# A change to a kernel

A Trainium2 kernel in raw Bass. Each change is traced through the code before it is run; then its result is given, and at the end why.

## The inputs

From the reference program:

~~~python
D_MODEL = 1024
BATCH = 1
SEQ = 256
DEPTH = 2
HEAD_DIM = 64
NSA_HEADS = 4
DIFF_HEADS = 4
FOX_HEADS = 8
NSA_WIDTH = NSA_HEADS * HEAD_DIM
DIFF_WIDTH = DIFF_HEADS * HEAD_DIM
FOX_WIDTH = FOX_HEADS * HEAD_DIM
MIX_WIDTH = NSA_WIDTH + DIFF_WIDTH + FOX_WIDTH
NSA_KV_HEADS = 1
NSA_GROUP = NSA_HEADS // NSA_KV_HEADS
NSA_BRANCHES = 3
CMP_BLOCK = 32
CMP_STRIDE = 16
CMP_HIDDEN = 256
SLC_BLOCK = 64
SLC_TOPK = 16
WINDOW = 512
DIFF_QK_DIM = HEAD_DIM // 2
DIFF_V_DIM = HEAD_DIM
D_FF = 2752
PLE_DIM = 256
ROPE_THETA = 10000.0
QUERY_BLOCK = 128
SLC_QUERY_BLOCK = 32
LN_EPS = 1e-5
NEG_BIG = -1e30
DEEPNORM_ALPHA = (2.0 * DEPTH) ** 0.25
DEEPNORM_BETA = (8.0 * DEPTH) ** -0.25
IN_SPLITS = (
    NSA_WIDTH,
    6 * NSA_KV_HEADS * HEAD_DIM,
    NSA_BRANCHES * NSA_HEADS,
    2 * DIFF_HEADS * DIFF_QK_DIM,
    2 * DIFF_HEADS * DIFF_QK_DIM,
    DIFF_HEADS * DIFF_V_DIM,
    FOX_WIDTH, FOX_WIDTH, FOX_WIDTH,
    FOX_HEADS,
)
IN_COLS = sum(IN_SPLITS)
N_MOD = 9
def setup_inputs(seed=0):
    out = dict(first_inputs(seed))
    for name, value in second_inputs(seed + 1).items():
        if name != "x":
            out[name + "_2"] = value
    return out
def setup_inputs(seed=0):
    import zlib
    import numpy as np
    out = dict(_drawn_inputs(seed))
    spreads = {}
    factors = {'fox_b_f': 51.448,
     'nsa_pos_k': 200.0,
     'nsa_pos_v': 200.0,
     'nsa_phi_k1': 28.798,
     'nsa_phi_k2': 28.361,
     'diff_lambda': 5.678,
     'diff_subln_g': 176.418,
     'ple_b_gate': 22.853,
     'conv_pw1_b_2': 8.0,
     'conv_dw_b_2': 6.09,
     'conv_ln_g_2': 3.005,
     'conv_ln_b_2': 8.0,
     'conv_pw2_b_2': 5.129,
     'attn_sink_2': 8.0,
     'nsa_phi_v1': 3.256,
     'nsa_phi_v2': 2.95}
    for name, (base, spread) in spreads.items():
        noise = np.random.default_rng([zlib.crc32(name.encode()), seed]).standard_normal(out[name].shape)
        drawn = base * np.exp(spread * noise) if base else spread * noise
        out[name] = __import__('jax').numpy.asarray(drawn.astype(out[name].dtype))
    for name, factor in factors.items():
        out[name] = (out[name] * factor).astype(out[name].dtype)
    return out
~~~

## The kernel

This version passes the check below. Parts that the changes do not touch are left out, as marked.

~~~python
import math
from contextlib import ExitStack
import numpy as np
import concourse.bass as bass
from concourse import mybir
P = 128
D = 1024
KT = D // P
S = 256
ST = S // P
DEPTH = 2
FF = 2816
FT = FF // P
HALF = P // 2
Q = 512
RING = 11
# ... lines 17 to 45 left out
def columns():
    widths = [("ident", P), ("swap64", P), ("swap32", P), ("swapax", P), ("mean", P), ("row_sel", 12), ("head_half", 2), ("low", P), ("high", P),
# ... lines 48 to 60 left out
def lay_constants(inp):
# ... lines 62 to 76 left out
    put("low", np.where(p[None, :] <= p[:, None], 0.0, NEG))
# ... lines 78 to 125 left out
def stream():
# ... lines 127 to 193 left out
    assert not fills
def fill_batches():
    kinds = ["conv" if kind == "up_half" else "ada" for kind, _, part, *_ in stream()
             if kind in ("ada", "up_half") or kind == "ada_part" and part[1] == 0]
    before = kinds.index("conv")
# ... lines 199 to 201 left out
def raw_quarters():
    return [raw for _, _, _, n, raw in stream() for _ in range(n)]
def lay_weights(inp):
# ... lines 205 to 252 left out
    items = list(stream())
# ... lines 254 to 319 left out
def build(nc, weights, consts, norms, x_in, tokens_in, ctx_in, out, n_quarters):
    place, width = columns()
    RAW = raw_quarters()
    BATCHES = fill_batches()
    quarters = [(kind, part, n) for kind, _, part, size, _ in stream() for n in range(size)]
# ... lines 325 to 333 left out
    with ExitStack() as stack:
# ... lines 335 to 338 left out
        ps = stack.enter_context(nc.psum_tensor("ps", [P, 8, 512], F32))
        raw = sb("raw", [P, RING, Q])
        high = sb("high", [P, RING, Q])
        low = sb("low", [P, RING, Q])
# ... lines 343 to 418 left out
        def q_split(n, low):
            return (zl if low else zh)[:, n, S:512] if n < 4 else h_split[:, low, (n - 4) // 2, (n - 4) % 2 * S:(n - 4) % 2 * S + S]
        def q_pair(n, low):
            return (zl if low else zh)[:, 2 * n:2 * n + 2, S:512] if n < 2 else h_split[:, low, n - 2, :].rearrange("p (a s) -> p a s", a=2)
        def k_split(n, low):
            return (zl if low else zh)[:, 4 + 2 * n:6 + 2 * n, S:512]
# ... lines 425 to 444 left out
        quarter_done = sem("quarter_done")
# ... lines 446 to 494 left out
        qk_high = sem("qk_high")
        qk_low = sem("qk_low")
        masks_ready = sem("masks_ready")
# ... lines 498 to 625 left out
        def _(sp):
            def load(n, source):
                sp.dma_start(raw[:, n, :], source).then_inc(landed[n], 16)
            def slot_free(q, lap=None):
# ... lines 630 to 632 left out
                elif RAW[before]:
                    sp.wait_ge(quarter_done, before + 1 + RING)
                else:
                    n = sum(not a for a in RAW[:before + 1])
# ... lines 637 to 644 left out
            while q < n_quarters:
                laps = 0
                while q + (laps + 1) * RING <= n_quarters and not any(RAW[q - RING + laps * RING:q + laps * RING]):
# ... lines 648 to 662 left out
        class PE:
# ... lines 664 to 691 left out
            def quarter(self, lap=None):
                q, lo = self.q, self.split + 1
                assert not RAW[q]
# ... lines 695 to 697 left out
                return high[:, q % RING, :], low[:, q % RING, :]
            def raw_quarter(self):
                q = self.q
                assert RAW[q]
# ... lines 702 to 870 left out
            def group_with_fill(self, n, a):
# ... lines 872 to 876 left out
                for g in range(2):
                    at = GATE_AT[n, a, g]
                    assert not RAW[at]
                    self.split += 1
                    pe.wait_ge(low_ready, self.split)
                    for i in range(4):
                        k = 4 * a + i
                        w = (high[:, at % RING, i * P:i * P + P], low[:, at % RING, i * P:i * P + P])
# ... lines 885 to 887 left out
                    for i in range(4):
                        f, strip = 4 * g + i, slice(32 * i, 32 * i + 32)
                        assert RAW[parts[f]]
# ... lines 891 to 900 left out
            def stream(self, n, bank=5):
                self.pe.wait_ge(masks_ready, 3)
                for _ in range(n):
                    self.mm(ps[:, bank, :], r(ident_r[:]), r(low_r[:].unsqueeze(1).broadcast_to([P, 4, P])), True, True, skip_group_check=True)
# ... lines 905 to 909 left out
            def post_norm(self, scale, eps, g, b):
# ... lines 911 to 926 left out
                self.stream(4, 0)
            def pre_norm(self, T, n, l):
# ... lines 929 to 940 left out
                else:
                    self.stream(4, 1)
# ... lines 943 to 947 left out
                assert sum(BATCHES[:self.turns]) >= fills_before(l, n)
                self.stream((4 if early else 1) if has_fill(n, l) else 12, 1)
# ... lines 950 to 969 left out
            def mixer(self, l):
# ... lines 971 to 1056 left out
                for t in range(ST):
                    for h in (0, 2, 1, 3):
                        q = slice(64 * (h % 2), 64 * (h % 2) + 64)
                        at = (2 * t + h // 2) * 16
                        m = self.mm(ps[:, 4 + h % 2, at:at + NC], proj[q, T_NQ + h // 2, t * P:t * P + P], kc[q, :], True, True)
                m.then_inc(cmp_scores, 1)
                pe.wait_ge(val_ready, va0 + 2)
                pair(6, 2)
                pe.wait_ge(cmp_probs, seen(cmp_probs))
                for t in range(ST):
                    m = nc.tensor.transpose(ps[:, 7, t * P:t * P + P], sc[:, t, :, :].rearrange("p a b -> p (a b)"), c("ident"))
                m.then_inc(cmp_turned, 1)
                pe.wait_ge(val_ready, seen(val_ready, 4))
                pair(7, 0)
                pair(8, 3)
                pe.wait_ge(cmp_t, seen(cmp_t))
                for t in range(ST):
                    for n in range(2):
                        at = n * S + t * P
                        self.mm(ps[:, 6, at:at + P], vc_diag[:, n * P:n * P + P], pc_t[:, t, :], t == 0 and n == 0, False, skip_group_check=True)
                pe.wait_ge(forget_low, seen(forget_low, 2))
                pe.wait_ge(qk_low, lo0 + 7)
                if l == 0:
                    pe.wait_ge(masks_ready, 3)
                e0, t0, s0, i0 = seen.now(exp_done), seen.now(probs_t_ready), seen.now(probs_scaled), seen.now(in_ready)
                c0, d0, n0 = seen.now(probs_t_copied), seen.now(diff_taken), len(MIXED)
                def scores(n):
                    t, _, _, both = MIXED[n]
                    if n >= 2:
                        pe.wait_ge(exp_done, e0 + 4 * (n - 1))
                    if n == OUT_LAST[1] + 1:
                        pe.wait_ge(qk_low, lo0 + 8)
                    kw = (t + 1) * P
                    own = slice(t * P, t * P + P)
                    for m in range(2):
                        for part, (a, b) in enumerate(((high_at, high_at), (low_at, high_at), (high_at, low_at))):
                            for i, maps in enumerate(both):
                                qt, kt, p0, wd, _, _ = maps[m]
                                rows = slice(p0, p0 + wd)
                                self.mm(ps[:, score_bank(2 * n + i), m * S:m * S + kw], r(a(qt)[rows, 0, own]), r(b(kt)[rows, 0, 0:kw]),
                                        m == 0 and part == 0, False, skip_group_check=True)
                    for i, maps in enumerate(both):
                        for m in range(2):
                            p0, wd, _, fh = maps[m][2:]
                            rows = slice(p0, p0 + wd)
                            if fh is not None:
                                self.mm(ps[:, score_bank(2 * n + i), m * S:m * S + kw], r(pick_r[rows, fh:fh + 1].broadcast_to([64, P])),
                                        r(forget_r[rows, 0:kw]), False, False, skip_group_check=True)
                    for i in range(2):
                        both = ps[:, score_bank(2 * n + i), :].rearrange("p (m k) -> p m k", m=2)[:, :, t * P:kw]
                        self.mm(both, r(ident_r[:]), r(low_r[:].unsqueeze(1).broadcast_to([P, 2, P])), False, True,
                                skip_group_check=True).then_inc(score_ready, 1)
                def turn_probs(n):
                    t = MIXED[n][0]
                    for i in range(2):
                        pe.wait_ge(probs_scaled, s0 + 2 * n + i + 1)
                        if n:
                            pe.wait_ge(probs_t_copied if i else probs_t_ready, (c0 if i else t0) + n)
                        for m in range(2):
                            for kb in range(t + 1):
                                to = (m * (t + 1) + kb) * P
                                o = nc.tensor.transpose(ps[:, 3 + i, to:to + P], probs[:, 2 * (n % 3) + i, m * S + kb * P:m * S + kb * P + P], c("ident"))
                        o.then_inc(turned, 1)
                def outputs(n):
                    t, _, g, both = MIXED[n]
                    first = n == 0 or MIXED[n - 1][2] != g
                    if first and g == 2:
                        pe.wait_ge(rms_out, l + 1)
                    if first and g == 3:
                        pe.wait_ge(in_ready, i0 + 1)
                    pe.wait_ge(probs_t_ready, t0 + n + 1)
                    pe.wait_ge(probs_t_copied, c0 + n + 1)
                    for m in range(2):
                        to = m * S + t * P
                        for kb in range(t + 1):
                            at = (m * (t + 1) + kb) * P
                            for i in range(2):
                                v = both[i][m][4]
                                o = self.mm(ps[64 * i:64 * i + 64, OUT_BANK[g], to:to + P], val[:, kb, v:v + 64], probs_t[:, 2 * (n % 2) + i, at:at + P],
                                            first and g != 1 and m == 0 and kb == 0, n == OUT_LAST[g] and m == 1 and kb == t, skip_group_check=True)
# ... lines 1137 to 1144 stand in the diff
                        outputs(n - 3)
                    if n == OUT_LAST[0] + 6:
                        pe.wait_ge(diff_squared, l + 1)
                        for m in range(2):
                            for t in range(ST):
                                at = m * S + t * P
                                o = self.mm(ps[:, 5, 4 * m + 2 * t:4 * m + 2 * t + 2], diff_sq[:, at:at + P], c("head_half"), m == 0 and t == 0,
                                            m == 1 and t == 1, skip_group_check=True)
                        o.then_inc(rms_ready, 1)
                seen(exp_done, 4 * n0), seen(probs_t_ready, n0), seen(probs_t_copied, n0), seen(probs_scaled, 2 * n0), seen(in_ready, 4), seen(qk_low, 8)
                self.fill(1, 2)
                pe.wait_ge(rms_inverse, l + 1)
                for m in range(2):
                    for t in range(ST):
                        at = m * S + t * P
                        for i in range(2):
                            h = 4 * m + 2 * t + i
                            o = self.mm(ps[64 * i:64 * i + 64, 0, at:at + P], rms[:, h:h + 1].broadcast_to([P, 64]), c("ident"), m == 0 and t == 0,
                                        m == 1 and t == 1, skip_group_check=True)
                o.then_inc(rms_spread, 1)
                def ready(f):
                    if f in (0, KT - 2):
                        pe.wait_ge(in_ready, i0 + (4 if f else 3))
                self.rows_product(KT, lambda f: (zh[:, HEAD_TILES[f], 0:S], zl[:, HEAD_TILES[f], 0:S]), ready)
            def values(self, o, rows):
                for a in range(4):
                    h, lo = self.quarter()
                    for t in rows:
                        for i in range(2):
                            k = 2 * a + i
                            at = 256 * (t - rows[0])
                            m = self.mm3(o[:, at:at + 256], self.z(k, slice(t * P, t * P + P)), (h[:, i * 256:i * 256 + 256], lo[:, i * 256:i * 256 + 256]),
                                         k == 0 and at == 0, k == KT - 1, skip_group_check=True)
                    self.done(m)
            def square_product(self, T, coming=None):
                for d in range(KT):
                    self.tile(y_tile(T, d), T, coming=coming if d == 0 else None)
            def residual(self, T, g):
                pass
            def conv(self):
                pe, seen = self.pe, self.seen
                coming = self.coming_input(512)
                for n in range(KT):
                    for a in range(2):
                        if n >= 2 and a == 0:
                            pe.wait_ge(conv_taken, seen.now(conv_taken) + n - 1)
                        if CONV_FILLS[n][a]:
                            self.group_with_fill(n, a)
                        else:
                            self.group([(ps[:, 2 * (n % 2) + g, :], True) for g in range(2)], 512, coming=coming if n == 0 else None, halves=(a,))
                for _ in range(TAIL_FILLS):
                    self.fill(6, 7)
                pe.wait_ge(conv_taken, seen(conv_taken, KT))
                for k in range(KT):
                    if k == 6:
                        self.turn_rows(7)
                    self.stat(512, 0, z_ready, conv_out, k)
                self.stream(12, 2)
                for k in range(KT):
                    if k % 2 == 0:
                        pe.wait_ge(sq_ready, seen(sq_ready))
                    self.power(512, 1, k)
                self.stream(6, 2)
                self.spread(512, 4)
                self.stream(14, 2)
                coming = self.coming_input(S)
                self.fills_out()
                self.group([(y_tile(512, d), True) for d in range(2)], 512, coming=coming)
                for d in range(2, KT):
                    self.tile(y_tile(512, d), 512)
            def attention(self):
                pe, seen = self.pe, self.seen
                i0 = seen.now(in_ready)
                p0, r0 = seen.now(proj_ready), seen.now(rope_ready)
                seen(in_ready, 2 * KT)
                def swap(n):
                    pe.wait_ge(proj_ready, p0 + n + 3)
                    if n >= 2:
                        pe.wait_ge(rope_ready, r0 + n)
                    self.mm(ps[:, 5 - n % 2, :], c("swapax"), q_at[:, 2 * n:2 * n + 2, :], True, True).then_inc(swapped, 1)
# ... lines 1225 to 1248 left out
                assert self.turns == self.fills
                def late_fill(a):
# ... lines 1251 to 1253 left out
                    for i in range(4):
                        k = 4 * part + i
                        at = self.q + KT * f + k
                        assert RAW[at]
# ... lines 1258 to 1331 left out
        class Act:
# ... lines 1333 to 1345 left out
            def high(self, lap=None):
                q, act = self.s, self.act
                self.s += 1
                if q >= len(RAW) or RAW[q]:
# ... lines 1350 to 1354 left out
                while lap is None and before >= 0 and RAW[before]:
# ... lines 1356 to 1359 left out
            def ahead(self, n=0):
                while self.s < self.q + n + AHEAD:
# ... lines 1362 to 1366 left out
            def split_x(self, T):
# ... lines 1368 to 1378 left out
                if not self.q:
# ... lines 1380 to 1383 left out
                    for dst, src in ((ident_r, "ident"), (low_r, "low"), (high_r, "high")):
                        self.f(r(dst[:]), c(src), ACT.Copy).then_inc(masks_ready, 1)
                    self.f(cs[:, :, 10:12], c("csil").rearrange("p (k c) -> p k c", k=KT), ACT.Silu).then_inc(cs_ready, 1)
            def ffn(self, T, rms=False):
# ... lines 1388 to 1420 left out
                for f in range(2, FT):
# ... lines 1422 to 1425 left out
                    while self.s < self.q + 2 * (f - 1) + AHEAD:
# ... lines 1427 to 1628 left out
            def next_high(self):
                while RAW[self.s]:
# ... lines 1631 to 1764 left out
        class Dve:
# ... lines 1766 to 1788 left out
            def low(self, lap=None):
                q = self.s
                self.s += 1
                if q >= len(RAW) or RAW[q]:
                    return
                self.n += 1
                self.dve.wait_ge(high_ready, self.n if lap is None else lap * (4 * STEPS) + self.n)
                self.tt(r(low[:, q % RING, :]), raw[:, q % RING, :], high[:, q % RING, :], ALU.subtract).then_inc(low_ready, 1)
            def ahead(self, n=0):
                while self.s < self.q + n + AHEAD:
                    self.low()
# ... lines 1800 to 1817 left out
            def ffn(self, T, rms=False):
# ... lines 1819 to 1824 left out
                if not rms:
                    for t in range(FT):
                        n = 2 if t == FT - 1 else 4
                        for _ in range(n):
                            self.low()
# ... lines 1830 to 1839 left out
                else:
                    h = hidden[:].rearrange("p (i j) n -> p i j n", i=LOOPS)
                    with v.Fori(0, LOOPS) as i:
                        for j in range(STEPS):
                            for _ in range(4):
                                self.low(i)
# ... lines 1846 to 1854 left out
                for f in range(2, FT):
# ... lines 1856 to 1861 left out
                    while self.s < self.q + 2 * (f - 1) + AHEAD:
                        self.low()
# ... lines 1864 to 1875 left out
            def take_cols(self, bank):
# ... lines 1877 to 1881 left out
                assert self.taken <= self.fills
# ... lines 1883 to 1976 left out
            def pre_norm(self, T, n, l):
# ... lines 1978 to 1985 left out
                assert self.taken >= fills_before(l, n)
# ... lines 1987 to 2036 left out
            def mixer(self, l):
# ... lines 2038 to 2054 left out
                    nc.vector.tensor_copy(val[:, :, 256 * n:256 * n + 256], ps[:, bank, :].rearrange("p (r m) -> p r m", r=2)).then_inc(val_ready, 1)
                self.used(4)
                v.wait_ge(proj_ready, pr0 + 1)
                raw = proj[:, T_CMP, :]
                for half in range(2):
                    rows = slice(64 * half, 64 * half + 64)
                    a = raw[rows, :]
                    window = bass.AP(a.tensor, a.offset, [list(a.ap[0]), [1, CMP_BLOCK], [CMP_STRIDE, NC]])
                    pos = c(f"pos{l}", rows).unsqueeze(2).broadcast_to([64, CMP_BLOCK, NC])
                    self.tt(block_kv[rows, :, NC * half:NC * half + NC], window, pos, ALU.add).then_inc(blocks_ready, 1)
                self.used(4)
                v.wait_ge(proj_ready, pr0 + 2)
                self.link(self.ts(fl[:, 3, :], proj[0:8, T_FORGET, :], c(f"fox_b{l}", slice(0, 8)), None, ALU.add))
                self.ts(fl[:, 2, :], fl[:, 3, :], 0.0, None, ALU.min).then_inc(forget_in, 1)
                self.q += 4
                self.used(4)
                self.rotate(proj[:, T_KSLC:T_KSLC + 2, :], 4, "nsa")
                self.q += 4
                self.used(4)
                self.rotate(proj[:, T_NQ:T_NQ + 2, :], 5, "nsa")
                v.wait_ge(forget_act, seen(forget_act))
                self.link(self.tt(fl[:, 3, :], fl[:, 1, :], fl[:, 2, :], ALU.subtract))
                nc.vector.tensor_tensor_scan(forget, fl[:, 3, :], fl[:, 3, :], 0.0, ALU.add, ALU.bypass).then_inc(forget_ready, 1)
                v.wait_ge(lam_act, seen(lam_act))
                self.link(self.stt(lam_s[:, 2:3], lam_s[:, 1:2], -lam_init, lam_s[:, 0:1], ALU.add, ALU.subtract))
                self.q += 4
                self.used(4)
                self.rotate(proj[:, T_DQ:T_DQ + 2, :], 4, "diff")
                self.q += 4
                self.used(4)
                values(0, 1)
                self.rotate(proj[:, T_DK:T_DK + 2, :], 5, "diff")
                lows_of(T_KSLC, 1)
                self.used(4)
                values(1, 2)
                lows_of(T_NQ, 2)
                v.wait_ge(hid_ready, seen(hid_ready))
                nc.vector.tensor_copy(hid4[:, :, :, 0:NC], hid[:, :, NC:2 * NC].unsqueeze(2).broadcast_to([P, 2, 4, NC])).then_inc(hid4_ready, 1)
                self.used(4)
                values(2, 3)
                v.wait_ge(forget_high, seen(forget_high, 2))
                for at in (32, 96):
                    self.tt(r(forget_r[at:at + 8, :]), forget, forget_r[0:8, :], ALU.subtract).then_inc(forget_low, 1)
                self.used(2)
                for h in range(4):
                    i = nc.vector.tensor_copy(vc_diag[32 * h:32 * h + 32, 64 * h:64 * h + 64], ps[32 * h:32 * h + 32, 4, 0:64])
                i.then_inc(kc_ready, 1)
                self.used(2)
                nc.vector.tensor_copy(val[:, :, 768:896], ps[:, 0, 0:S].rearrange("p (r m) -> p r m", r=2)).then_inc(val_ready, 1)
                v.wait_ge(kc_swapped, seen(kc_swapped))
                self.link(self.tt(kc_t[:], ps[:, 5, 0:NC], c("kc_sin"), ALU.mult))
                self.link(self.tt(kc[:], kc[:], c("kc_cos"), ALU.mult))
                self.tt(kc[:], kc[:], kc_t[:], ALU.add).then_inc(kc_ready, 1)
                self.used(4)
                foxes(0, 1)
                v.wait_ge(cmp_scores, seen(cmp_scores))
                add = c("cmp_add").rearrange("p (t c) -> p t c", t=ST).unsqueeze(2).broadcast_to([P, ST, 2, NC])
                for i in range(2):
                    src = ps[:, 4 + i, 0:64].rearrange("p (t s c) -> p t s c", t=ST, s=2)[:, :, :, 0:NC]
                    self.link(self.tt(sc[:, :, i:4:2, 0:NC], src, add, ALU.add))
                s3 = sc[:].rearrange("p t h c -> p (t h) c")[:, :, 0:NC]
                self.link(nc.vector.tensor_reduce(cmp_m[:], s3, AX.X, ALU.max))
                self.tt(s3, s3, cmp_m[:].unsqueeze(2).broadcast_to([P, 8, NC]), ALU.subtract).then_inc(cmp_in, 1)
                v.wait_ge(cmp_exp, seen(cmp_exp))
                self.link(nc.vector.tensor_reduce(cmp_s[:], s3, AX.X, ALU.add))
                self.link(nc.vector.reciprocal(cmp_m[:], cmp_s[:]))
                g = gates[:].rearrange("p t (h b) -> p t h b", h=4)
                self.tt(cmp_s[:].rearrange("p (t h) -> p t h", t=ST), cmp_m[:].rearrange("p (t h) -> p t h", t=ST), g[:, :, :, 0], ALU.mult)
                for t in range(ST):
                    mul = c("cmp_mul")[:, t * NC:t * NC + NC].unsqueeze(1).broadcast_to([P, 4, NC])
                    i = self.tt(sc[:, t, :, 0:NC], sc[:, t, :, 0:NC], mul, ALU.mult)
                self.link(i)
                for t in range(ST):
                    i = self.tt(sc[:, t, :, 0:NC], sc[:, t, :, 0:NC], cmp_s[:, 4 * t:4 * t + 4].unsqueeze(2).broadcast_to([P, 4, NC]), ALU.mult)
                i.then_inc(cmp_probs, 1)
                self.used(4)
                foxes(1, 2)
                self.used(4)
                foxes(2, 0)
                self.used(4)
# ... lines 2135 to 2142 stand in the diff
                    t = MIXED[n][0]
                    for i in range(2):
                        j = 2 * n + i
                        v.wait_ge(score_ready, s0 + j + 1)
                        m = nc.vector.tensor_reduce(neg_max[:, j, :], ps[:, score_bank(j), :].rearrange("p (m k) -> p m k", m=2)[:, :, 0:(t + 1) * P],
                                                    AX.X, ALU.max, negate=True)
                    m.then_inc(max_ready, 1)
                def total(n):
                    t, kind, _, _ = MIXED[n]
                    both = coef[:, 2 * n:2 * n + 2, :]
                    v.wait_ge(exp_done, seen(exp_done, 4))
                    m = nc.vector.reciprocal(both, sums[:, 2 * n:2 * n + 2, :])
                    if kind in ("slc", "win"):
                        self.link(m)
                        m = self.tt(both, both, gates[:, t, :].rearrange("p (m i b) -> p i m b", m=2, i=2)[:, :, :, 1 if kind == "slc" else 2], ALU.mult)
                    if kind == "diff1":
                        self.link(m)
                        m = self.ts(both, both, lam_s[:, 2:3], None, ALU.mult)
                    m.then_inc(coef_ready, 1)
                def copy(n):
                    v.wait_ge(turned, t0 + 2 * n + 1)
                    w = 2 * (MIXED[n][0] + 1) * P
                    nc.vector.tensor_copy(probs_t[:, 2 * (n % 2), 0:w], ps[:, 3, 0:w]).then_inc(probs_t_ready, 1)
                def low_out(g):
                    v.wait_ge(heads_ready, h0 + g)
                    at = OUT_TILE[g]
                    self.tt(r(zl[:, at:at + 2, 0:S]), out_tiles(g), zh[:, at:at + 2, 0:S], ALU.subtract).then_inc(in_ready, 1)
                def rms_of():
                    v.wait_ge(rms_ready, seen(rms_ready))
                    nc.vector.tensor_copy(rms[:], ps[:, 5, 0:8]).then_inc(rms_out, 1)
                for n in range(n0 + 4):
                    if n < n0:
                        maxima(n)
                    if 1 <= n <= n0:
# ... lines 2177 to 2182 stand in the diff
                        low_out(OUT_LAST.index(n - 4))
# ... lines 2184 to 2189 stand in the diff
                v.wait_ge(heads_ready, h0 + 4)
                self.tt(r(zl[:, 2:4, 0:S]), diff_z.rearrange("p (k s) -> p k s", k=2), zh[:, 2:4, 0:S], ALU.subtract).then_inc(in_ready, 1)
                seen(score_ready, 2 * n0), seen(turned, 2 * n0), seen(heads_ready, 4), seen(out_ready, 4)
                for _ in range(3):
                    self.used(4)
                self.ahead(4)
                self.q += 4
            def last_product(self):
                self.by_tile, self.paired = True, False
            def residual(self, T, g):
                v, seen = self.dve, self.seen
                assert self.taken >= GROUPS * (self.residuals // 3) + 2 * g + 2
                self.residuals += 1
                for k, h, cols in pieces(T):
                    if h == 0 and (T == 512 or k % 2 == 0):
                        self.y_wait(T, k if T == 512 else k + 1)
                    self.stt(x[:, k, cols], y_tile(T, k)[:, cols], mods[:, g, k, h:h + 1], x[:, k, cols], ALU.mult, ALU.add).then_inc(res_ready, 1)
                v.wait_ge(res_ready, seen(res_ready, KT * T // S))
            def conv(self):
                v, seen = self.dve, self.seen
                for n in range(KT):
                    nc.vector.memset(conv_in[:, n, :, 0:PAD], 0.0)
                    i = nc.vector.memset(conv_in[:, n, :, PAD + S:], 0.0)
                self.link(i)
                w = c("conv_w").rearrange("p (k t) -> p k t", k=KT)
                def gate(n):
                    v.wait_ge(sig_ready, seen(sig_ready))
                    self.stt(conv_in[:, n, :, PAD:PAD + S], ps[:, 2 * (n % 2), :].rearrange("p (a s) -> p a s", a=2), c("pw1_b")[:, n:n + 1],
                             gated[:, n % 2, :].rearrange("p (a s) -> p a s", a=2), ALU.add, ALU.mult).then_inc(conv_taken, 1)
                    v.wait_ge(conv_taken, seen(conv_taken))
                def phase(n):
                    for a in range(2):
                        for _ in range(CONV_FILLS[n][a]):
                            self.filled()
                        self.q += 2
                    self.n += sum(not raw for raw in RAW[self.s:self.q])
                    self.s = max(self.s, self.q)
                def next_gate(n):
                    v.wait_ge(quarter_done, self.q + RING)
                    gate(n)
                    if n < KT - 1:
                        phase(n + 1)
                phase(0)
                next_gate(0)
                for n in range(KT):
                    acc = ps[:, 4 + n % 2, :].rearrange("p (a s) -> p a s", a=2)
                    part = conv_out[:, n, :].rearrange("p (a s) -> p a s", a=2)
                    first = SIDES[n]
                    if n == 0:
                        self.link(self.ts(acc, conv_in[:, n, :, 0:S], w[:, n, 0:1], c("conv_b")[:, n:n + 1], ALU.mult, ALU.add))
                        first = 1
                    else:
                        v.wait_ge(side_added, side_before[n] + SIDES[n])
                    for t in range(first, TAPS):
                        last = t == TAPS - 1
                        i = self.stt(part if last else acc, conv_in[:, n, :, t:t + S], w[:, n, t:t + 1], part if n and t == first else acc, ALU.mult, ALU.add)
                        if last:
                            i.then_inc(z_ready, 1)
                        else:
                            self.link(i)
                        if n == 0 and t == PAD:
                            next_gate(1)
                        if n == 1 and t in (first + 3, TAPS - 3):
                            next_gate(2 if t == first + 3 else 3)
                        if 1 < n < KT - 2 and t == TAPS - 6:
                            next_gate(n + 2)
                        if n == KT - 2 and t == first:
                            for _ in range(TAIL_FILLS):
                                self.filled()
                        if (n, t) in ((0, 18), (1, TAPS - 6), (3, first + 8), (5, first + 8), (7, TAPS - 3)):
                            self.take_cols(7)
                assert not any(RAW[self.q:self.q + AHEAD])
                self.n += AHEAD
                self.s = self.q + AHEAD
                v.wait_ge(low_ready, self.n)
                v.wait_ge(z_ready, seen(z_ready, KT))
                v.wait_ge(stat_ready, seen(stat_ready))
                for k in range(0, KT, 2):
                    self.tt(conv_out[:, k:k + 2, :], conv_out[:, k:k + 2, :], ps[:, 0, :].unsqueeze(1).broadcast_to([P, 2, 512]), ALU.subtract).then_inc(dev_ready, 1)
                v.wait_ge(dev_ready, seen(dev_ready, 4))
# ... lines 2270 to 2286 left out
            def attention(self):
# ... lines 2288 to 2312 left out
                assert not any(RAW[self.q:self.q + AHEAD])
# ... lines 2314 to 2371 left out
        def _(pool):
            pool.dma_start(x[:, :, S:512], tokens_in).then_inc(tokens_landed, 16)
            starts, at, late_at = [], 0, None
            for kind, key, _, n, _ in stream():
# ... lines 2376 to 2382 left out
            def split(q):
                pool.wait_ge(high_ready, sum(not a for a in RAW[:q + 1]))
                nc.gpsimd.tensor_tensor(r(low[:, q % RING, :]), raw[:, q % RING, :], high[:, q % RING, :], ALU.subtract).then_inc(low_ready, 1)
# ... lines 2386 to 2417 left out
            pool.wait_ge(low_ready, sum(not a for a in RAW[:starts[8]]))
# ... lines 2419 to 2468 left out
~~~

## The check

Each version is built for the chip and then run in the instruction-level simulator with its race detector on. The run must end, and the outputs must be finite and agree with the reference within bounds. A version can fail by a data race, a semaphore race, a deadlock, NaN or inf, wrong values, a read of memory that it has not written, or a refusal by the build. The simulator fills memory that was never written with NaN and refuses most reads of bytes that still belong to an earlier tile.

## Change 1, to the kernel above

~~~diff
--- before.py
+++ after.py
@@ -1137,8 +1137,12 @@
                     if n == OUT_LAST[g]:
                         o.then_inc(out_ready, 1)
                 for n in range(n0 + 3):
+                    if n == 2:
+                        self.stream(3)
                     if n < n0:
                         scores(n)
+                    if n == 2:
+                        self.stream(3)
                     if 2 <= n < n0 + 2:
                         turn_probs(n - 2)
                     if n >= 3:
@@ -2135,8 +2139,6 @@
                 lows_of(T_DQ, 3)
                 lows_of(T_DK, 4)
                 foxes(3, 3)
-                while self.s < self.q + KT + 3:
-                    self.low()
                 v.wait_ge(tokens_ready, self.norms - self.norms // 3)
                 s0, t0, h0, o0, n0 = seen.now(score_ready), seen.now(turned), seen.now(heads_ready), seen.now(out_ready), len(MIXED)
                 def maxima(n):
@@ -2177,6 +2179,8 @@
                         total(n - 1)
                     if 2 <= n < n0 + 2:
                         copy(n - 2)
+                    if 2 <= n < 5:
+                        self.low()
                     if n == OUT_LAST[0] + 7:
                         rms_of()
                     if n - 4 in OUT_LAST[1:]:
@@ -2184,6 +2188,7 @@
                     if n == n0 + 1:
                         v.wait_ge(rms_act, seen(rms_act))
                         nc.vector.reciprocal(rms[:], rms[:]).then_inc(rms_inverse, 1)
+                assert all(RAW[self.q:self.q + KT]) and self.s >= self.q + KT
                 self.fill(1, 2)
                 v.wait_ge(rms_spread, seen(rms_spread))
                 self.stt(diff_z, diff_out, subg[:, 0:1], ps[:, 0, :], ALU.mult, ALU.mult).then_inc(diff_scaled, 1)
~~~

### Trace

1. The hunks in order.
   - PE: in the mixer loop at `n == 2`, `self.stream(3)` goes before and after `scores(2)`. It uses default bank 5, `ident_r`, `low_r` and `masks_ready`.
   - DVE: the pre-loop `while self.s < self.q + KT + 3: self.low()` goes. It touched `raw`, `high`, `low`, `high_ready` and `low_ready`.
   - DVE: one `self.low()` is added after `copy` at n = 2, 3, 4.
   - DVE: a build-time assert is added before `self.fill(1, 2)`.

2. Operands of the stream. Each matmul is `ps[:, 5, :]` from `r(ident_r[:])` and `low_r` broadcast `[P, 4, P]`: 512 fp32 columns, exactly one bank, start and stop both True. Act writes both operands before its three `masks_ready` increments, and `stream` waits for 3. Legal and initialised.

3. Does anyone still read bank 5 at n = 2? Its last writers are the `kc` swap and the compressed scores, `ps[:, 4 + h % 2, ...]`. DVE reads the swap in `kc_t` and the scores in the two `sc` adds, then increments `cmp_probs`. PE waits for `cmp_probs` before the transpose into bank 7, so those reads are finished. The later `pair(7, 0)` and `pair(8, 3)` match `foxes(2, 0)` and `foxes(3, 3)`, naming banks 0 and 3. The body of `pair` is left out.

4. Is bank 5 a score bank or already an output accumulator? The `score_bank` and `OUT_BANK` tables are left out.
   - The rms matmuls write `ps[:, 5, ...]` at `n == OUT_LAST[0] + 6`, amid the pipeline. Group 2 waits for `rms_out` before its first write, which fits groups 0 and 2 using bank 5.
   - Group 1 omits its start flag because the compressed product already sits in bank 6; group 3 waits for a low of group 1.
   - Turned probabilities use banks 3 and 4.
   
   Bank 5 is therefore an output bank whose first use is `outputs(0)` at n = 3, after both streams. The unfinished sum in bank 6 is untouched.

5. Could stream data leak into the sums? `outputs(0)` has start True for m = 0, kb = 0 on both halves, `64*i:64*i+64`. The Trainium skill's PSUM page says such a matmul clears the bits of the whole bank over the quadrants written. The two halves cover all four quadrants. Later columns find clear bits and overwrite. TensorE matmuls complete in program order, so the streams land first. Closed.

6. How many lows move? `used` and `AHEAD` are left out; the repeated `used(4)`, `q += 4` and final `ahead(4)` suggest `used` performs `ahead(n)` and advances q. Before the loop, s is then about q + AHEAD. The old loop reached q + 11; the new calls reach s + 3. For AHEAD = 8 the sets are equal: q+8, q+9, q+10. For 7, the first call is a raw skip and q+10 falls to the later `used(4)`, whose `ahead` catches it. The new assert checks that q..q+7 are raw and that s has passed them, so no split needed by the fill is lost.

7. Can the delayed lows deadlock? `low` waits for `high_ready`. The old DVE demanded these highs before `maxima(0)`, hence before any `max_ready` of this loop. Since that completed, Act cannot have placed them behind loop results. The moved waits ask no more, later.

8. Does anyone need the lows sooner? Mixer PE work from the loop up to `self.fill(1, 2)` contains no `quarter()`; its fill uses raw quarters. The first split user is `rows_product`, after `rms_spread`.
   - SP: loading q+8..q+10 reuses slots of q-3..q-1, whose lows are already done. Loading q+11 follows raw quarter q, so it needs `quarter_done`. Only q+19 follows q+8 and would need its low. No cycle through SP.
   - Pool: its printed wait on `low_ready` is tied to `starts[8]`; its mixer work is omitted, and nothing printed feeds this loop from it.

9. Trips on DVE.
   - n = 2: maxima(2), total(1), copy(0), low. `copy(0)` waits for `turned` t0+1; PE's `turn_probs(0)` follows `scores(2)` and needs only `probs_scaled`.
   - n = 3: copy(1), low. PE's `outputs(0)` needs `probs_t_ready` from copy(0), already incremented.
   - n = 4: copy(2), low; then only maxima, totals and copies to the end.
   
   Each low waits on Act alone, and by step 7 Act's highs are not behind loop results, so PE's wait cannot close a circle.

10. Could a moved low race? It reads raw and high slots and writes the low slot of quarter q-3 or later. Act's high into the same ring slot must follow the release of that older quarter, and `high_ready` carries that order to DVE. PE has no further use of the old slot in the loop. `low_ready` counts rise in the same quarter order, since `self.s` advances inside `low`.

11. Weighing. No failure follows from printed lines. The riskiest new access is the stream's write to bank 5; the `cmp_probs` wait closes it on the old side and the start flag in `outputs(0)` on the new. Hidden tables (`score_bank`, `AHEAD`, Act's order) leave modest doubt. Values should be unchanged; a pass is forecast.

Verdict before the run: it passes the check (chance of passing: 88 in 100).

### Result

The version passed the check. It also gave the right result on a Trainium2 chip.

## Why change 1 passed

A near version failed with a data race:

~~~text
PsumBankConflict: PSUM bank conflict (core 0): PE WRITE(ps) and the earlier Activation READ(ps) both use PSUM bank 3, partitions 0-31, and nothing orders them: the earlier instruction is Activation instruction #276 and engine PE is only synchronized with Activation instructions through #275.
Prior Instruction I-20385 : ACT Activation wait:S[quarter_done]>=217 out=[dt.float32r@zh_set+3328:[[4096, 128], [512, 2], [1, 256]]] in=[dt.float32@ps_set+1536:[[4096, 128], [1, 512]], 0, 1, 0] func=ActivationFunctionType.Copy  update:S[qk_high]++1
[cut]
~~~

From that version to this one:

~~~diff
--- before.py
+++ after.py
@@ -1139,9 +1139,9 @@
                 for n in range(n0 + 3):
                     if n == 2:
-                        self.stream(3, 3)
+                        self.stream(3)
                     if n < n0:
                         scores(n)
                     if n == 2:
-                        self.stream(3, 3)
+                        self.stream(3)
                     if 2 <= n < n0 + 2:
                         turn_probs(n - 2)
~~~

The place where this could most easily have broken is the first `self.stream(3)` at `n == 2`. It runs before `scores(2)`, so before that trip's `exp_done` wait, and writes a whole bank.

With the default `bank=5`, the last printed users are the compressed scores. DVE reads them in the two `sc` adds, then issues `cmp_probs`. PE passes `pe.wait_ge(cmp_probs, seen(cmp_probs))` before the loop, so those reads are over.

The near version differed only in `self.stream(3, 3)`. Its message names a PE write against Activation #276 (I-20385), a Copy from bank 3 into `zh` that increments `qk_high`. This is likely the high copy of `pair(8, 3)`. Before the loop PE waits only for `qk_low` at `lo0 + 7`; the wait for `lo0 + 8` stands at `OUT_LAST[1] + 1`. The message agrees: PE is synchronised only through #275.

In the passing kernel the first printed loop write to bank 3 is `turn_probs(0)`, behind `probs_scaled`, which likely carries Act's later work.

The deciding rule, that engines sharing a bank and quadrant must be ordered, is in the message and the Trainium skill's PSUM page.

The trace in hindsight. The forecast was right. Step 3 decided it, with the `cmp_probs` wait closing the old readers of bank 5.

Step 9 is false in "then only maxima, totals and copies to the end": the DVE loop also runs `rms_of()`, `low_out(...)` and, at `n == n0 + 1`, the reciprocal of `rms`.

Steps 4 and 5 inferred the use of bank 5 without the left-out `score_bank` and `OUT_BANK`. Step 6 guessed `used` and `AHEAD`; step 8 rested on the left-out body of `fill`, and step 10 on Act's left-out slot waits. The passing run settles the doubts over the bank and the three delayed lows for this schedule; it does not confirm the guessed table values.

To carry over. When filler matmuls are added to a PE stream, check for the chosen PSUM bank that PE has already waited for every other engine's last read or write there. A wait one count short, or placed later in the loop, leaves the bank open unless another wait carries that read or write.
